# A change to a kernel

A Trainium2 kernel in raw Bass. Each change is traced through the code before it is run; then its result is given, and at the end why.

## The inputs

From the reference program:

~~~python
D_MODEL = 1024
BATCH = 1
SEQ = 512
DEPTH = 2
HEAD_DIM = 64
ATTN_W = D_MODEL // 2
N_Q_HEADS = ATTN_W // HEAD_DIM
N_KV_HEADS = N_Q_HEADS // 4
GQA_GROUP = N_Q_HEADS // N_KV_HEADS
KV_W = N_KV_HEADS * HEAD_DIM
CONV_W = D_MODEL // 4
CONV_HEADS = CONV_W // HEAD_DIM
CONV_K = 3
FFT_W = D_MODEL // 4
FFT_GROUP_DIM = 64
FFT_GROUPS = FFT_W // FFT_GROUP_DIM
MIX_W = ATTN_W + CONV_W + FFT_W
IN_SIZES = (ATTN_W, KV_W, KV_W, ATTN_W, CONV_W, CONV_W, CONV_W, CONV_W, FFT_W, FFT_W)
IN_W = sum(IN_SIZES)
GRID_W = 64
ROPE_THETA = 10000.0
ROPE_HALF = HEAD_DIM // 2
Q_BLOCK = 128
RMS_EPS = 1e-6
LN_EPS = 1e-5
DEEPNORM_ALPHA = (2 * DEPTH) ** 0.25
DEEPNORM_BETA = (8 * DEPTH) ** -0.25
ADA_SCALE = 0.1
N_EVEN = (DEPTH + 1) // 2
N_ODD = DEPTH // 2
D_FF = 2816
FFN_RES = 0.5
NORM_EPS = 1e-6
CHUNK = 64
CONV_W_2 = 4
GLA_HEADS = 4
GLA_DK = 64
GLA_DV = 128
GLA_LORA = 16
GLA_GATE_NORM = 16.0
GLA_QK = GLA_HEADS * GLA_DK
GLA_V = GLA_HEADS * GLA_DV
GDN_HEADS = 4
GDN_DK = 128
def setup_inputs(seed=0):
    out = dict(first_inputs(seed))
    for name, value in second_inputs(seed + 1).items():
        if name != "x":
            out[name + "_2"] = value
    return out
def setup_inputs(seed=0):
    import zlib
    import numpy as np
    out = dict(_drawn_inputs(seed))
    spreads = {}
    factors = {'b_ada': 4.133,
     'q_gain': 8.0,
     'k_gain': 8.0,
     'rwkv_a0_2': 3.509,
     'rwkv_k_k_2': 12.143,
     'rwkv_ln_w_2': 2.96,
     'rwkv_ln_b_2': 6.693,
     'lru_ba_2': 64.0,
     'lru_bx_2': 45.066,
     'lru_conv_b_2': 3.206}
    for name, (base, spread) in spreads.items():
        noise = np.random.default_rng([zlib.crc32(name.encode()), seed]).standard_normal(out[name].shape)
        drawn = base * np.exp(spread * noise) if base else spread * noise
        out[name] = __import__('jax').numpy.asarray(drawn.astype(out[name].dtype))
    for name, factor in factors.items():
        out[name] = (out[name] * factor).astype(out[name].dtype)
    return out
~~~

## The kernel

This version passes the check below. Parts that the changes do not touch are left out, as marked.

~~~python
from contextlib import ExitStack
import numpy as np
import concourse.bass as bass
from concourse import mybir
F32 = mybir.dt.float32
F32R = mybir.dt.float32r
ALU = mybir.AluOpType
ACT = mybir.ActivationFunctionType
AX_X = mybir.AxisListType.X
P = 128
D = 1024
T = 512
KT = D // P
TT = T // P
DEPTH = 2
ALPHA = (2 * DEPTH) ** 0.25
CH = 64
NCH = T // CH
D_FF = 2816
FT = D_FF // P
HALVES = (12, 10)
SLOTS = 4
SPLIT = 2
UNIT = KT * P
LEVELS = 6
DECAY = float(np.exp(-0.5))
Q0, K0, V0, GA0, CU0, CB0, CC0, GC0, FU0, GF0, N_FIRST = 0, 4, 5, 6, 10, 12, 14, 16, 18, 20, 22
GQ0, GK0, GV0, GG0, SM0, DQ0, DK0, DV0, DZ0, N_EVEN = 0, 2, 4, 8, 12, 13, 17, 21, 25, 29
GLR_ROW, DA_ROW, DB_ROW, EG_ROW, ED_ROW = 0, 32, 64, 0, 96
R0, RK0, RV0, WA0, GL0, LX0, LY0, N_ODD = 0, 4, 8, 12, 13, 14, 18, 22
STREAM = []
# ... lines 32 to 44 left out
N_UNITS = _n - SPLIT
# ... lines 46 to 49 left out
WIDTH = {"k": UNIT, "d0": HALVES[0] // 2 * P, "d1": HALVES[1] // 2 * P}
VECS = [("c", 8), ("bada", 48), ("qg", 2), ("kg", 2), ("cw", 12), ("lng", 16), ("lnb", 16),
        ("nw", 96), ("lorab", 2), ("glan", 1), ("gdnconv", 48), ("alog", 1), ("dtb", 1), ("gdnn", 1),
        ("mu", 14), ("w0", 4), ("a0", 4), ("kk", 4), ("ka", 4), ("rk", 4), ("lnw", 4), ("lnbb", 4),
        ("lconv", 16), ("lconvb", 4), ("lba", 4), ("lbx", 4), ("lam", 4),
        ("eps6", 1), ("eps5", 1), ("epsg", 1), ("one", 1)]
VCOL, _n = {}, 0
for _name, _count in VECS:
    VCOL[_name] = _n
    _n += _count
NV = _n
CSTS = [("cos", T), ("sin", T), ("reset", T), ("ident", P), ("incl", P), ("strict", P),
# ... lines 62 to 68 left out
NC = _n
SMALLS = [("fmix", 2 * 2 * P), ("lora", 2 * P), ("wa2", 4 * P), ("g2", 4 * P), ("lwa", 4 * P), ("lwx", 4 * P)]
# ... lines 71 to 74 left out
NS = _n
def step_counter(name, sem, known, seen):
    count, inside = [0], []
    def signal(step=None):
        count[0] += 1
        if step is not None:
            assert (name, step) not in seen, step
            seen[name, step] = (count[0], 0, 1)
            inside.append(step)
        return sem, 1
    def so_far():
        return sem, count[0]
    def begin_loop():
        inside[:] = []
        return count[0]
    def end_loop(first, rounds):
        body = count[0] - first
        for step in inside:
            seen[name, step] = (seen[name, step][0], body, rounds)
        count[0] = first + body * rounds
    def done(*step, i=None, lag=0):
        first, body, rounds = known.get((name, step if len(step) > 1 else step[0]), (1000, 0, 1))
        if i is None:
            return sem, first + body * (rounds - 1)
        assert not known or first - lag * body > 0, step
        return sem, i * body + (first - lag * body)
    return signal, so_far, begin_loop, end_loop, done
def write_program(nc, known, x_in, w_k, w_d0, w_d1, w_ada, vec_in, cst_in, small_in, dft_in, out):
    with ExitStack() as ctx:
        def sb(name, shape, dt=F32):
            return ctx.enter_context(nc.sbuf_tensor(name, shape, dt))
        def sem(name):
            return ctx.enter_context(nc.semaphore(name))
        X = sb("residual", [P, KT, T])
        with nc.sbuf_tensor("work", [P, 48, T], F32) as BIG:
            pass
        HID = sb("hidden", [P, 24, T], F32R)
        sb("outputs", [P, 8, T])
        H = sb("normed", [P, 2 * KT, T], F32R)
        RING = sb("ring", [P, SLOTS, UNIT])
        WH = sb("weights_high", [P, SPLIT, UNIT], F32R)
        WL = sb("weights_low", [P, SPLIT, UNIT], F32R)
        CST = sb("constants", [P, NC])
        VEC = sb("vectors", [P, NV])
        SMALL = sb("small_weights", [P, NS])
        GATE = sb("silu_gate", [P, 4, T])
        RSTD = sb("rstd", [P, 2, T])
        MOD = sb("modulation", [P, 2, 24])
        STAT = sb("softmax_stats", [P, 4, 32])
        LRUV = sb("lru_vectors", [P, 16])
        STATE = sb("state", [P, 4 * P])
        PS = [ctx.enter_context(nc.psum_tensor(f"bank{i}", [P, T], F32)) for i in range(8)]
# ... lines 127 to 136 left out
        pe_signal, pe_so_far, pe_begin_loop, pe_end_loop, pe_done = step_counter("pe", sem("pe_steps"), known, seen)
        act_signal, act_so_far, act_begin_loop, act_end_loop, act_done = step_counter("act", sem("act_steps"), known, seen)
        dve_signal, dve_so_far, dve_begin_loop, dve_end_loop, dve_done = step_counter("dve", sem("dve_steps"), known, seen)
        def v(name, j=0):
            return VEC[:, VCOL[name] + j:VCOL[name] + j + 1]
        def cst(name, a=0, b=None):
            c, n = CCOL[name]
            return CST[:, c + a:c + (n if b is None else b)]
        def tile(i):
            return BIG[:, i, :]
        def by_tt(ap):
            return ap.rearrange("p (t c) -> p t c", t=TT)
        def by_chunk(ap):
            return ap.rearrange("p (n c) -> p n c", c=CH)
        def mask4(name):
            return cst(name).unsqueeze(1).broadcast_to([P, TT, P])
        def mask_chunks(name):
            return cst(name + "c").unsqueeze(1).broadcast_to([P, 4, CH])
        def col(tt, w=P):
            return slice(tt * w, tt * w + w)
        def loaded(u, i=None):
            value = 16 * (u // SLOTS + 1)
            return w_loaded[u % SLOTS], value if i is None else i * 16 + value
        def units(sem, u, i=None):
            return sem, u + 1 if i is None else i * SLOTS + (u + 1)
# ... lines 162 to 166 left out
        def token_major(name):
            if name in ("first0", "first1"):
                return V0, V0 + 1
            if name == "mix0":
                return GV0, GV0 + 4
            return 0, 0
# ... lines 173 to 185 left out
        def v4(name):
            return VEC[:, VCOL[name]:VCOL[name] + 4]
        Y_FIRST = [0, 1, 2, 3, 10, 11, 18, 19]
        Y_MIX = [[44, 45, 46, 47, 25, 26, 27, 28], [44, 45, 46, 47, 0, 1, 2, 3]]
        GATT = [29, 30, 33, 34]
        HSQ = {"gla": [35, 36, 41, 42], "gdn": [0, 1, 2, 3]}
        def gla_state(j, c):
            return tile(37 + 2 * j + (c - 1) // 4)[:, col((c - 1) % 4)]
        INV = {"gdn": ([tile(i) for i in (17, 18, 19, 20)], [tile(i) for i in (41, 42, 43, 24)],
                       [tile(i) for i in (4, 5, 6, 7)], [tile(21), tile(12)], [tile(22), tile(23)]),
               "rwkv": tuple([tile(i)[:, 0:256], tile(i)[:, 256:512]] for i in (33, 34, 35, 40, 41))}
        RT = {"a": tile(22), "v": tile(23), "bd": tile(12), "kd": tile(32), "z": tile(43), "w": tile(40),
              "aak": tile(42), "rb": tile(33), "rk": tile(34)}
        def hc(h):
            return slice((h % 2) * 256 + h // 2 * 64, (h % 2) * 256 + h // 2 * 64 + 64)
        block = ctx.enter_context(nc.Block())
        @block.sync
        def _(sp):
            sp.dma_start(CST[:], cst_in).then_inc(consts_in, 16)
            sp.dma_start(VEC[:], vec_in).then_inc(consts_in, 16)
            sp.dma_start(X[:], x_in).then_inc(consts_in, 16)
            sp.dma_start(SMALL[:], small_in).then_inc(consts_in, 16)
            for q in range(6):
                if q >= 3:
                    sp.wait_ge(*pe_done("mod", q - 3))
                sp.dma_start(BIG[:, 16 * (q % 3):16 * (q % 3) + 16, :], w_ada[q]).then_inc(ada_in[q % 3], 16)
            views = {"k": w_k.rearrange("u p n -> p u n"), "d0": w_d0.rearrange("u p n -> p u n"),
                     "d1": w_d1.rearrange("u p n -> p u n")}
            def load(name, kind, j, i=None):
                u = UNIT0[name] + j
                at = IN_ARRAY[name] + j
                if u >= SLOTS:
                    sp.wait_ge(*units(unit_split, u - SLOTS, i))
                where = at if i is None else i * SLOTS + at
                sp.dma_start(RING[:, u % SLOTS:u % SLOTS + 1, 0:WIDTH[kind]],
                             views[kind][:, bass.ds(where, 1), :]).then_inc(w_loaded[u % SLOTS], 16)
            for name, count, kind in STREAM:
                peeled = SLOTS if name == "first0" else 0
                for j in range(peeled):
                    load(name, kind, j)
                groups = (count - peeled) // SLOTS
                if groups:
                    with sp.Fori(0, groups, 1) as i:
                        for j in range(SLOTS):
                            load(name, kind, peeled + j, i)
                for j in range(peeled + groups * SLOTS, count):
                    load(name, kind, j)
            sp.wait_ge(*dve_done("x", "end"))
            sp.dma_start(out, X[:]).then_inc(out_stored, 16)
            sp.wait_ge(out_stored, 16)
        @block.gpsimd
        def _(pool):
            for l in range(DEPTH):
                pool.wait_ge(tile_copied, COPIED[f"first{l}"] + N_FIRST)
                pool.dma_start(BIG[:, 34:42, :], dft_in).then_inc(dft_in_s, 16)
        @block.tensor
        def _(pe):
            def mm(o, lhsT, rhs, start=True, stop=True):
                return pe.matmul(o, lhsT, rhs, start=start, stop=stop, skip_group_check=True)
            def step(ins, *name):
                ins.then_inc(*pe_signal(name if len(name) > 1 else name[0]))
            def drain(ins):
                ins.then_inc(*pe_signal())
                pe.wait_ge(*pe_so_far())
            def modulation(q):
                pe.wait_ge(ada_in[q % 3], 16 * (q // 3 + 1))
                for u in range(8):
                    for k in range(KT):
                        w = BIG[:, 16 * (q % 3) + 2 * u + k // 4, col(k % 4)]
                        ins = mm(PS[7][:, 8 * q + u:8 * q + u + 1], w, v("c", k), start=(k == 0), stop=(k == KT - 1))
                step(ins, "mod", q)
            def product(o, wh, wl, h, low, start, stop):
                mm(o, wh, h, start=start, stop=False)
                mm(o, wh, low, start=False, stop=False)
                return mm(o, wl, h, start=False, stop=stop)
            def project(name):
                def unit(j, i, is_tm):
                    u, c = UNIT0[name] + j, COPIED[name] + j
                    pe.wait_ge(*units(unit_split, u, i))
                    if c >= 4:
                        pe.wait_ge(tile_copied, c - 3 if i is None else i * SLOTS + (c - 3))
                    wh, wl, bank = WH[:, u % SPLIT, :], WL[:, u % SPLIT, :], PS[c % 4]
                    if is_tm:
                        for tt in range(TT):
                            for k in range(KT):
                                ins = product(bank[:, col(tt)], H[:, k, col(tt)], H[:, KT + k, col(tt)],
                                              wh[:, col(k)], wl[:, col(k)], k == 0, k == KT - 1)
                    else:
                        for k in range(KT):
                            ins = product(bank[:], wh[:, col(k)], wl[:, col(k)], H[:, k, :], H[:, KT + k, :],
                                          k == 0, k == KT - 1)
                    ins.then_inc(unit_used, 1)
                pe.wait_ge(*dve_done("h", name))
                for at, groups, width, is_tm in segments(name):
                    if groups > 1:
                        with pe.Fori(0, groups, 1) as i:
                            for j in range(width):
                                unit(at + j, i, is_tm)
                    else:
                        for j in range(width):
                            unit(at + j, None, is_tm)
            def mean_over_features(norm, what, source, bank, after):
                for k in range(KT):
                    pe.wait_ge(*after(k))
                    ins = mm(bank[:], cst("onesD"), source(k), start=(k == 0), stop=(k == KT - 1))
                step(ins, what, norm)
            def mean_square(norm):
                mean_over_features(norm, "ms", lambda k: tile(k), PS[7], lambda k: act_done("sq", norm, k))
            def layer_norm(norm, after):
                mean_over_features(norm, "mean", lambda k: X[:, k, :], PS[6], lambda k: after)
                mean_square(norm)
# ... lines 297 to 303 left out
                def scores(w):
                    hh, qt = w // 4, w % 4
                    t, s = hh // 2, 64 * (hh % 2)
                    if w == 0:
                        pe.wait_ge(*dve_done("rope", l, 4))
                    if w >= 2:
                        pe.wait_ge(*act_done("exp", l, w - 2))
                    step(mm(PS[w % 2][:], tile(Q0 + t)[s:s + 64, col(qt)], tile(K0)[s:s + 64, :]), "score", l, w)
                def turn(w):
                    hh, qt = w // 4, w % 4
                    pe.wait_ge(*dve_done("probs", l, w))
                    if w >= 2:
                        pe.wait_ge(*act_done("pT", l, w - 2))
                    for st in range(TT):
                        ins = pe.transpose(PS[2 + w % 2][:, col(st)], tile(22 + w % 2)[:, col(st)], cst("ident"))
                    step(ins, "turned", l, w)
                def values(hh):
                    t, s, pt = hh // 2, 64 * (hh % 2), 24 + 4 * (hh % 2)
                    pe.wait_ge(*act_done("pT", l, 4 * hh + 3))
                    if t >= 2 and s == 0:
                        pe.wait_ge(*dve_done("yattn", l, t - 2))
                    for st in range(TT):
                        ins = mm(PS[4 + t % 2][s:s + 64, :], tile(V0)[:, st * P + s:st * P + s + 64],
                                 tile(pt + st), start=(st == 0), stop=(st == TT - 1))
                    step(ins, "attn", l, hh)
# ... lines 329 to 384 left out
            def head_norms(m):
                for h in range(4):
                    pe.wait_ge(*act_done("hsq", m, h))
                    step(mm(PS[h][:], cst("ones128"), tile(HSQ[m][h])), "hms", m, h)
# ... lines 389 to 391 left out
                def blocks(o, left, right):
                    if m[0] == "gdn":
                        for tt in range(TT):
                            ins = mm(o[:, col(tt)], left[:, col(tt)], right[:, col(tt)])
                    else:
                        for r in (slice(0, CH), slice(CH, P)):
                            for j in range(4):
                                ins = mm(o[r, col(j, CH)], left[r, col(j, CH)], right[r, col(j, CH)])
                    return ins
                def nx(q):
                    pe.wait_ge(*dve_done("nT", m, q))
                    step(blocks(PS[3 * (q % 2)], nts[q % 2], xs[q % len(lt)]), "nx", m, q)
# ... lines 404 to 520 left out
            def lru():
                for j in range(4):
                    pe.wait_ge(*dve_done("lconv", j))
                    mm(PS[j][:], SMALL[:, SCOL["lwa"] + j * P:SCOL["lwa"] + (j + 1) * P], tile(22 + j))
                    step(mm(PS[4 + j][:], SMALL[:, SCOL["lwx"] + j * P:SCOL["lwx"] + (j + 1) * P], tile(22 + j)),
                         "lgate", j)
# ... lines 527 to 549 left out
                    def pairs(bank, left, right):
                        for c in (2 * tt, 2 * tt + 1):
                            r = CH * (c % 2)
                            for h in range(8):
                                j, s = h // 2, 64 * (h % 2)
                                ins = mm(PS[bank + h % 2][r:r + CH, col(j, CH)], tile(left + j)[s:s + 64, col(c, CH)],
                                         tile(right + j)[s:s + 64, col(c, CH)])
                        return ins
# ... lines 558 to 608 left out
                                ins = mm(PS[1][s:s + 64, col(j, 64)], RT["kd"][r, hc(h)], RT["v"][r, hc(h)],
                                         start=False, stop=True)
                            step(ins, "rupd", c)
                        for h in range(8):
                            j, s = h // 2, 64 * (h % 2)
                            y = PS[2][s:s + 64, j * P + CH * odd:j * P + CH * odd + CH]
                            mm(y, RT["z"][r, hc(h)], RT["rb"][r, hc(h)], start=(s not in started), stop=False)
                            started.add(s)
                            ins = mm(y, RT["v"][r, hc(h)], RT["rk"][r, hc(h)], start=False, stop=(odd == 1))
                        drain(ins)
                    step(mm(PS[5][0:1, 0:1], cst("ident")[:, 0:1], cst("ident")[:, 0:1]), "ry", tt)
                pe.wait_ge(*act_done("ry", TT - 1))
                for j in range(4):
                    step(mm(PS[j][:], cst("blk64"), tile(j)), "gmean", j)
                for j in range(4):
                    pe.wait_ge(*act_done("gsq", j))
                    step(mm(PS[4 + j][:], cst("blk64"), tile(22 + j)), "gvar", j)
                for j in range(4):
                    pe.wait_ge(*dve_done("gcentred", j))
                    step(mm(PS[j][:], SMALL[:, SCOL["g2"] + j * P:SCOL["g2"] + (j + 1) * P], tile(GL0)), "gout", j)
            pe.wait_ge(consts_in, 64)
            for q in range(6):
                modulation(q)
            for l in range(DEPTH):
                layer_norm(("ln", l), dve_done("x", "first", l - 1) if l else (consts_in, 64))
                project(f"first{l}")
                rope_and_attention(l)
                fourier(l)
                project(f"firstout{l}")
                layer_norm(("pln", l), dve_done("res", l))
            for i in range(DEPTH):
                mean_square(("pre", f"{i}0"))
                ffn(f"{i}0")
                mean_square(("pre", f"mix{i}"))
                project(f"mix{i}")
                if i % 2 == 0:
                    linear_attention()
                    delta_rule()
                else:
                    lru()
                    rwkv()
                project(f"mixout{i}")
                mean_square(("post", f"mix{i}"))
                mean_square(("pre", f"{i}1"))
                ffn(f"{i}1")
        @block.scalar
        def _(act):
            def a(o, i, func, *name, bias=0.0, scale=1.0, chain=True, accum=None):
                extra = {} if accum is None else {"accum_out": accum}
                ins = nc.scalar.activation(o, i, func, bias=bias, scale=scale, **extra)
                ins.then_inc(*act_signal((name if len(name) > 1 else name[0]) if name else None))
                if chain:
                    act.wait_ge(*act_so_far())
            def squares(norm, source, after):
                for k in range(KT):
                    act.wait_ge(*after(k))
                    a(tile(k), source(k), ACT.Square, "sq", norm, k, chain=False)
                act.wait_ge(*pe_done("ms", norm))
                a(RSTD[:, 0, :], PS[7][:], ACT.Sqrt, "sd", norm, bias=v("eps5" if norm[0] in ("ln", "pln") else "eps6"))
            def high(u, i=None):
                act.wait_ge(*loaded(u, i))
                if u >= SPLIT:
                    act.wait_ge(*units(unit_used, u - SPLIT, i))
                nc.scalar.activation(WH[:, u % SPLIT, :], RING[:, u % SLOTS, :], ACT.Copy).then_inc(unit_high, 1)
            def split_tiles(name, source, after=None):
                for k in range(KT):
                    act.wait_ge(*(after or dve_done("t", name, k)))
                    a(H[:, k, :], source(k), ACT.Copy, "t", name, k, chain=False)
            def project(name, dest):
                def unit(j, i):
                    c = COPIED[name] + j
                    high(UNIT0[name] + j + SPLIT, i)
                    at = dest + j if i is None else i * SLOTS + (dest + j)
                    nc.scalar.activation(BIG[:, bass.ds(at, 1), :], PS[c % 4][:].unsqueeze(1),
                                         ACT.Copy).then_inc(tile_copied, 1)
                for at, groups, width, _ in segments(name):
                    if groups > 1:
                        with act.Fori(0, groups, 1) as i:
                            for j in range(width):
                                unit(at + j, i)
                    else:
                        for j in range(width):
                            unit(at + j, None)
                count = dict((n, c) for n, c, _ in STREAM)[name]
                act.wait_ge(tile_copied, COPIED[name] + count)
            def rope_and_attention(l):
# ... lines 695 to 699 left out
                for t0, n in ((GA0, 4), (GC0, 2), (GF0, 2)):
                    a(BIG[:, t0:t0 + n, :], BIG[:, t0:t0 + n, :], ACT.Silu, "gates", l, t0)
                for w in range(33):
                    if w < 32:
# ... lines 704 to 708 left out
                    if w:
# ... lines 710 to 714 left out
                        pt = 24 + 4 * (hh % 2)
                        a(BIG[:, pt:pt + 4, col(u % 4)], by_tt(PS[2 + u % 2][:]), ACT.Copy, "pT", l, u, chain=False)
            def fourier(l):
                act.wait_ge(*pe_done("fmix", l))
                a(tile(24), PS[6][:], ACT.Copy, "fmix", l, chain=False)
                for tt in range(TT):
                    act.wait_ge(*pe_done("ft", l, tt))
                    a(tile(25 + tt), PS[tt][:], ACT.Copy, "ft", l, tt, chain=False)
            def ffn(f):
                for q, half in enumerate(HALVES):
                    up, down = UNIT0[f"ffn{f}{q}"], UNIT0[f"down{f}{q}"]
                    first = act_begin_loop()
                    with act.Fori(0, half // 2, 1) as i:
                        for j in range(2):
                            high(up + 2 * j + SPLIT, i)
                            act.wait_ge(*dve_done("gated", f, q, j, i=i, lag=1))
                            a(GATE[:, j, :], PS[2 * j][:], ACT.Silu, "silu", f, q, j, chain=False)
                            high(up + 2 * j + 1 + SPLIT, i)
                            act.wait_ge(*dve_done("gated", f, q, j, i=i))
                            a(HID[:, bass.ds(i * 2 + j, 1), :], GATE[:, 2 + j:3 + j, :], ACT.Copy, "hidden", f, q, j,
                              chain=False)
                    act_end_loop(first, half // 2)
                    first = act_begin_loop()
                    with act.Fori(0, KT // 2, 1) as i:
                        for j in range(2):
                            high(down + 2 * j + SPLIT, i)
                            high(down + 2 * j + 1 + SPLIT, i)
                            if q == 0:
                                a(BIG[:, bass.ds(i * 2 + (24 + j), 1), :], PS[4 + j][:].unsqueeze(1), ACT.Copy,
                                  "downed", f, q, j, chain=False)
                    act_end_loop(first, KT // 2)
                squares(("post", f), lambda k: tile(24 + k), lambda k: dve_done("downed", f, 1, 1))
            def head_norms(m, bank):
                for h in range(4):
                    act.wait_ge(*pe_done("o", m, h))
                    a(tile(HSQ[m][h]), PS[bank + h][:], ACT.Square, "hsq", m, h, chain=False)
                for h in range(4):
                    act.wait_ge(*pe_done("hms", m, h))
                    a(tile(HSQ[m][h]), PS[h][:], ACT.Sqrt, "hsd", m, h, bias=v("eps6"), chain=False)
            def invert(m):
                lt, _, _, _, ps = INV[m[0]]
                for q in range(LEVELS * len(lt)):
                    act.wait_ge(*pe_done("nx", m, q))
                    a(ps[q % 2], PS[3 * (q % 2)][:, 0:ps[0].shape[1]], ACT.Copy, "nx", m, q, chain=False)
            def softplus_part(o, x):
                a(o, x, ACT.Abs)
                a(o, o, ACT.Exp, scale=-1.0)
            def linear_attention():
# ... lines 763 to 766 left out
                for j in range(2):
                    a(tile(31 + j), tile(31 + j), ACT.Ln, "lsig", j, bias=v("one"))
                for j in range(2):
                    act.wait_ge(*dve_done("dl", j))
                    a(tile(35 + j), tile(31 + j), ACT.Exp, scale=1 / 16)
                    a(tile(29 + j), tile(31 + j), ACT.Exp, scale=-1 / 16)
                    a(tile(33 + j), tile(33 + j), ACT.Exp, "gexp", j, scale=1 / 16)
                a(BIG[:, GG0:GG0 + 4, :], BIG[:, GG0:GG0 + 4, :], ACT.Silu, "ggate")
                for j in range(2):
                    act.wait_ge(*pe_done("kdT", j))
                    a(tile(31 + j), PS[2 + j][:], ACT.Copy, "kdT", j)
                head_norms("gla", 4)
            def delta_rule():
                for t in range(12):
                    act.wait_ge(*dve_done("dconv", t))
                    a(tile(t), tile(t), ACT.Silu, "dconv", t)
                a(BIG[:, DZ0:DZ0 + 4, :], BIG[:, DZ0:DZ0 + 4, :], ACT.Silu, "zgate")
                for t in range(8):
                    a(tile(13 + t), tile(t), ACT.Square, "l2sq", t, chain=False)
# ... lines 786 to 788 left out
                a(STAT[g, 0, 0:1], v("alog")[g], ACT.Exp)
                a(tile(21)[g], tile(21)[g], ACT.Ln, "dsp", bias=v("one")[g])
                act.wait_ge(*dve_done("rows0"))
                a(tile(22)[b], tile(SM0)[b], ACT.Sigmoid, "beta")
# ... lines 793 to 848 left out
            def rwkv():
# ... lines 850 to 870 left out
                for tt in range(TT):
# ... lines 872 to 885 left out
                    act.wait_ge(*pe_done("ry", tt))
                    a(BIG[:, 0:4, col(tt)], by_tt(PS[2][:]), ACT.Copy, "ry", tt)
                for j in range(4):
                    act.wait_ge(*dve_done("gcentred", j))
# ... lines 890 to 926 left out
        def _(dve):
            ve = nc.vector
            def d(ins, *name, chain=True):
                ins.then_inc(*dve_signal((name if len(name) > 1 else name[0]) if name else None))
                if chain:
                    dve.wait_ge(*dve_so_far())
            def stt(o, a, s, b, op0, op1):
                return ve.scalar_tensor_tensor(out=o, in0=a, scalar=s, in1=b, op0=op0, op1=op1)
            def reciprocal_std(norm):
                dve.wait_ge(*act_done("sd", norm))
                d(ve.reciprocal(RSTD[:, 1, :], RSTD[:, 0, :]))
            def low(u, i=None):
                dve.wait_ge(*units(unit_high, u, i))
                if u >= SPLIT:
                    dve.wait_ge(*units(unit_used, u - SPLIT, i))
                ve.tensor_tensor(WL[:, u % SPLIT, :], RING[:, u % SLOTS, :], WH[:, u % SPLIT, :].bitcast(F32),
                                 ALU.subtract).then_inc(unit_split, 1)
            def lows(name):
                count = dict((n, c) for n, c, _ in STREAM)[name]
                u, groups = UNIT0[name] + SPLIT, count // SLOTS
                if groups:
                    with dve.Fori(0, groups, 1) as i:
                        for j in range(SLOTS):
                            low(u + j, i)
                for j in range(groups * SLOTS, count):
                    low(u + j)
            def split_tiles(name, source):
                for k in range(KT):
                    dve.wait_ge(*act_done("t", name, k))
                    d(ve.tensor_tensor(H[:, KT + k, :], source(k), H[:, k, :].bitcast(F32), ALU.subtract),
                      *(("h", name) if k == KT - 1 else ()), chain=(k == 3))
            def layer_norm(norm, l, first):
                dve.wait_ge(*pe_done("mean", norm))
                for k in range(KT):
                    d(ve.tensor_tensor(tile(8 + k), X[:, k, :], PS[6][:], ALU.subtract), "xc", norm, k, chain=False)
                reciprocal_std(norm)
                for k in range(KT):
                    if first:
                        d(ve.tensor_tensor(tile(8 + k), tile(8 + k), RSTD[:, 1, :], ALU.mult))
                        d(ve.tensor_scalar(tile(8 + k), tile(8 + k), MOD[:, l, 8 + k:9 + k], MOD[:, l, k:k + 1],
                                           ALU.mult, ALU.add), "t", f"first{l}", k)
                    else:
                        d(stt(X[:, k, :], tile(8 + k), v("lng", 8 * l + k), RSTD[:, 1, :], ALU.mult, ALU.mult))
                        d(ve.tensor_scalar(X[:, k, :], X[:, k, :], v("lnb", 8 * l + k), None, ALU.add),
                          *(("x", "first", l) if k == KT - 1 else ()))
                if first:
                    split_tiles(f"first{l}", lambda k: tile(8 + k))
            def pre_norm(name, w):
                reciprocal_std(("pre", name))
                for k in range(KT):
                    d(stt(tile(8 + k), X[:, k, :], v("nw", w * 8 + k), RSTD[:, 1, :], ALU.mult, ALU.mult),
                      "t", name, k, chain=(k == KT - 1))
                split_tiles(name, lambda k: tile(8 + k))
            def post_norm(name, w, factor):
                reciprocal_std(("post", name))
                for k in range(KT):
                    d(stt(tile(24 + k), tile(24 + k), v("nw", w * 8 + k), RSTD[:, 1, :], ALU.mult, ALU.mult))
                    d(stt(X[:, k, :], tile(24 + k), factor, X[:, k, :], ALU.mult, ALU.add),
                      *(("x", name) if k == KT - 1 else ()), chain=(k == KT - 1))
            def modulation():
                dve.wait_ge(consts_in, 64)
                dve.wait_ge(*pe_done("mod", 5))
                d(ve.tensor_tensor(MOD[:].rearrange("p l n -> p (l n)"), PS[7][:, 0:48],
                                   VEC[:, VCOL["bada"]:VCOL["bada"] + 48], ALU.add))
                d(ve.tensor_scalar(MOD[:, :, 8:24], MOD[:, :, 8:24], 1.0, None, ALU.add))
            def rope_and_attention(l):
                dve.wait_ge(tile_copied, COPIED[f"first{l}"] + N_FIRST)
                for t in range(5):
                    dve.wait_ge(*act_done("rsd", l, t))
                    d(ve.reciprocal(tile(22 + t), tile(22 + t)))
                    gain = v("kg", l) if t == K0 else v("qg", l)
                    d(stt(tile(t), tile(t), gain, tile(22 + t), ALU.mult, ALU.mult), "rn", l, t)
                for t in range(5):
                    dve.wait_ge(*pe_done("rot", l, t))
                    d(ve.tensor_tensor(tile(22 + t), PS[t][:], cst("sin"), ALU.mult))
                    d(ve.tensor_tensor(tile(t), tile(t), cst("cos"), ALU.mult))
                    d(ve.tensor_tensor(tile(t), tile(t), tile(22 + t), ALU.add), "rope", l, t)
                for w in range(34):
                    if w < 32:
                        dve.wait_ge(*pe_done("score", l, w))
                        d(ve.reduce_max(STAT[:, 0, w:w + 1], PS[w % 2][:], AX_X))
                        d(ve.tensor_scalar(STAT[:, 1, w:w + 1], STAT[:, 0, w:w + 1], -0.125, None, ALU.mult),
                          "negmax", l, w, chain=False)
                    if 1 <= w <= 32:
                        u = w - 1
# ... lines 1012 to 1021 left out
            def short_conv(l):
                for j in range(2):
                    u, y, w = tile(32 + j), tile(Y_FIRST[4 + j]), 6 * l + j
                    d(ve.tensor_tensor(u, tile(CC0 + j), tile(CU0 + j), ALU.mult))
                    d(ve.tensor_scalar(y, u, v("cw", w + 2), None, ALU.mult))
                    d(stt(y[:, 1:T], u[:, 0:T - 1], v("cw", w), y[:, 1:T], ALU.mult, ALU.add))
                    d(stt(y[:, 0:T - 1], u[:, 1:T], v("cw", w + 4), y[:, 0:T - 1], ALU.mult, ALU.add))
                    d(ve.tensor_tensor(y, y, tile(CB0 + j), ALU.mult))
                    d(ve.tensor_tensor(y, y, tile(GC0 + j), ALU.mult))
            def residual(l):
                dve.wait_ge(tile_copied, COPIED[f"firstout{l}"] + KT)
                for k in range(KT):
                    d(ve.tensor_scalar(tile(24 + k), tile(24 + k), MOD[:, l, 16 + k:17 + k], None, ALU.mult))
                    d(stt(X[:, k, :], X[:, k, :], ALPHA, tile(24 + k), ALU.mult, ALU.add),
                      *(("res", l) if k == KT - 1 else ()), chain=(k == KT - 1))
            def ffn(f):
                for q, half in enumerate(HALVES):
                    up, down = UNIT0[f"ffn{f}{q}"], UNIT0[f"down{f}{q}"]
                    first = dve_begin_loop()
                    with dve.Fori(0, half // 2, 1) as i:
                        for j in range(2):
# ... lines 1043 to 1045 left out
                            dve.wait_ge(*act_done("hidden", f, q, j, i=i, lag=1))
                            d(ve.tensor_tensor(GATE[:, 2 + j, :], GATE[:, j, :], PS[2 * j + 1][:], ALU.mult),
                              "gated", f, q, j, chain=False)
                            dve.wait_ge(*act_done("hidden", f, q, j, i=i))
                            dve.wait_ge(*dve_done("gated", f, q, j, i=i))
                            d(ve.tensor_tensor(HID[:, bass.ds(i * 2 + (12 + j), 1), :], GATE[:, 2 + j:3 + j, :],
                                               HID[:, bass.ds(i * 2 + j, 1), :].bitcast(F32), ALU.subtract),
                              "hidden", f, q, j, chain=False)
                    dve_end_loop(first, half // 2)
                    first = dve_begin_loop()
                    with dve.Fori(0, KT // 2, 1) as i:
                        for j in range(2):
                            low(down + 2 * j + SPLIT, i)
                            low(down + 2 * j + 1 + SPLIT, i)
                            if q == 1:
                                at = bass.ds(i * 2 + (24 + j), 1)
                                d(ve.tensor_tensor(BIG[:, at, :], PS[4 + j][:].unsqueeze(1), BIG[:, at, :], ALU.add),
                                  "downed", f, q, j, chain=False)
                    dve_end_loop(first, KT // 2)
            def head_norms(m, bank, ys, gain, gate0):
                for h in range(4):
                    dve.wait_ge(*act_done("hsd", m, h))
                    r = tile(HSQ[m][h])
                    d(ve.reciprocal(r, r))
                    d(stt(r, PS[bank + h][:], gain, r, ALU.mult, ALU.mult))
                    d(ve.tensor_tensor(tile(ys[h]), r, tile(gate0 + h), ALU.mult), "yh", m, h)
# ... lines 1072 to 1075 left out
                def mask(name):
                    return mask4(name) if m[0] == "gdn" else mask_chunks(name)
                def by4(ap):
                    return ap.rearrange("p (t c) -> p t c", t=4)
# ... lines 1080 to 1082 left out
                def update(q):
                    h, bank = q % b, 3 * (q % 2)
                    dve.wait_ge(*pe_done("xnx", m, q))
                    if q < n - b:
                        d(ve.tensor_tensor(xs[h], xs[h], PS[bank + 1][:, 0:width], ALU.subtract), chain=False)
                    d(ve.tensor_tensor(xts[h], xts[h], PS[bank + 2][:, 0:width], ALU.subtract),
                      *(("inv", m) if q == n - 1 else ()))
# ... lines 1090 to 1231 left out
            def rwkv():
                n = LX0
                d(ve.tensor_tensor(BIG[:, 22:22 + n, 1:T], BIG[:, 0:n, 0:T - 1], BIG[:, 0:n, 1:T], ALU.subtract),
                  chain=False)
                d(ve.tensor_scalar(BIG[:, 22:22 + n, 0:1], BIG[:, 0:n, 0:1], -1.0, None, ALU.mult))
                for t in (WA0, GL0, *range(WA0)):
                    d(stt(tile(t), tile(22 + t), v("mu", t), tile(t), ALU.mult, ALU.add), "shift", t)
# ... lines 1239 to 1271 left out
                    def masked(o, bank, name, sign=None):
                        for g in range(2):
                            o4 = o[:, 256 * g:256 * g + 256].rearrange("p (j c) -> p j c", j=4)
                            x4 = PS[bank + g][:, 0:256].rearrange("p (j c) -> p j c", j=4)
                            if sign is None:
                                ins = ve.tensor_tensor(o4, x4, mask_chunks(name), ALU.mult)
                            else:
                                ins = stt(o4, x4, sign, mask_chunks(name), ALU.mult, ALU.mult)
                            if g == 0:
                                d(ins, chain=False)
                        return ins
# ... lines 1283 to 1297 left out
                                  *(("ruc", c) if g else ()), chain=bool(g))
                        else:
                            d(ve.memset(STAT[:, 3, 0:1], 0.0), "ruc", c)
                        if c < NCH - 1:
                            dve.wait_ge(*pe_done("rupd", c))
                            if c == 0:
                                d(ve.tensor_copy(STATE[:, 0:256], PS[1][:, 0:256]), "rstate", c)
                            else:
                                for j in range(4):
                                    d(stt(STATE[:, col(j, 64)], STATE[:, col(j, 64)],
                                          STAT[:, 2, 8 * j + c:8 * j + c + 1], PS[1][:, col(j, 64)],
                                          ALU.mult, ALU.add), *(("rstate", c) if j == 3 else ()), chain=(j == 3))
                for j in range(4):
                    dve.wait_ge(*pe_done("gmean", j))
                    dve.wait_ge(*act_done("ry", TT - 1))
                    d(ve.tensor_tensor(tile(j), tile(j), PS[j][:], ALU.subtract), "gcentred", j, chain=False)
                for j in range(4):
                    dve.wait_ge(*act_done("gsd", j))
                    d(ve.reciprocal(tile(22 + j), tile(22 + j)))
                    d(stt(tile(j), tile(j), v("lnw", j), tile(22 + j), ALU.mult, ALU.mult))
                    d(stt(tile(j), tile(j), v("lnbb", j), tile(14 + j), ALU.add, ALU.add))
                    dve.wait_ge(*pe_done("gout", j))
                    d(ve.tensor_tensor(tile(j), tile(j), PS[j][:], ALU.mult), "t", "mixout1", 4 + j)
            for u in range(SPLIT):
                low(u)
            modulation()
            for l in range(DEPTH):
                layer_norm(("ln", l), l, True)
                lows(f"first{l}")
                rope_and_attention(l)
                short_conv(l)
                for j in range(2):
                    dve.wait_ge(*pe_done("four", l, j))
                    d(ve.tensor_tensor(tile(Y_FIRST[6 + j]), PS[4 + j][:], tile(GF0 + j), ALU.mult), "four", l, j)
                split_tiles(f"firstout{l}", lambda k: tile(Y_FIRST[k]))
                lows(f"firstout{l}")
                residual(l)
                layer_norm(("pln", l), l, False)
            for i in range(DEPTH):
                pre_norm(f"{i}0", 6 * i)
                ffn(f"{i}0")
                post_norm(f"{i}0", 6 * i + 1, 0.5)
                pre_norm(f"mix{i}", 6 * i + 2)
                lows(f"mix{i}")
                if i % 2 == 0:
                    linear_attention()
                    delta_rule()
                else:
                    lru()
# ... lines 1347 to 1355 left out
    return seen
def _units(w, k_tiles=KT):
    k, n = w.shape
    return w.reshape(k_tiles, P, n // P, P).transpose(2, 1, 0, 3).reshape(n // P, P, k_tiles * P)
def _columns(a):
    return a.reshape(-1, P).T
def _heads_order():
    return np.concatenate([np.arange(h * 64, h * 64 + 64) for t in range(4) for h in (t, 4 + t)])
def _weights(a):
    heads, k_units, down0, down1 = _heads_order(), [], [], []
    for l in range(DEPTH):
        w = a["w_in"][l]
        k_units.append(_units(np.concatenate([w[:, heads], w[:, 512:768], w[:, 768 + heads], w[:, 1280:]], 1)))
        w = a["w_out"][l]
        k_units.append(_units(np.concatenate([w[heads], w[512:]], 0)))
    def ffn(i, j):
        at = 0
        for half, down in zip(HALVES, (down0, down1)):
            f = slice(at * P, (at + half) * P)
            g, u = _units(a["ffn_w_gate_2"][i, j][:, f]), _units(a["ffn_w_up_2"][i, j][:, f])
            k_units.append(np.stack([g, u], 1).reshape(2 * half, P, UNIT))
            w = a["ffn_w_down_2"][i, j][f].reshape(2, half // 2, P, KT, P)
            down.append(w.transpose(3, 0, 2, 1, 4).reshape(2 * KT, P, half // 2 * P))
            at += half
    for i in range(DEPTH):
        ffn(i, 0)
        if i % 2 == 0:
            w = a["even_w_in_2"][i // 2]
            small = np.zeros((D, P), w.dtype)
            small[:, GLR_ROW:GLR_ROW + 16] = w[:, 1536:1552]
            small[:, DA_ROW:DA_ROW + 4] = w[:, 3600:3604]
            small[:, DB_ROW:DB_ROW + 4] = w[:, 3604:3608]
            k_units.append(_units(np.concatenate([w[:, :1536], small, w[:, 1552:3600]], 1)))
            k_units.append(_units(a["even_w_out_2"][i // 2]))
        else:
            k_units.append(_units(a["odd_w_in_2"][i // 2]))
            w = a["odd_w_out_2"][i // 2]
            k_units.append(_units(np.concatenate([w[512:], w[:512]], 0)))
        ffn(i, 1)
    k_units.append(k_units[0][:SPLIT])
    return np.concatenate(k_units), np.concatenate(down0), np.concatenate(down1)
def _vectors(a):
    dt = a["x"].dtype
    out = np.zeros((P, NV), dt)
    def put(name, x, rows=slice(None)):
        out[rows, VCOL[name]:VCOL[name] + x.shape[1]] = x
# ... lines 1402 to 1415 left out
    for name, key in (("mu", "rwkv_mu"), ("w0", "rwkv_w0"), ("a0", "rwkv_a0"), ("kk", "rwkv_k_k"), ("ka", "rwkv_k_a"),
                      ("rk", "rwkv_r_k"), ("lnw", "rwkv_ln_w"), ("lnbb", "rwkv_ln_b"), ("lconv", "lru_conv_w"),
                      ("lconvb", "lru_conv_b"), ("lba", "lru_ba"), ("lbx", "lru_bx"), ("lam", "lru_lambda")):
        put(name, _columns(a[key + "_2"]))
    for name, value in (("eps6", 1e-6), ("eps5", 1e-5), ("epsg", 64e-5), ("one", 1.0)):
        out[:, VCOL[name]] = value
    return out
# ... lines 1423 to 1440 left out
def _constants():
    f32 = np.float32
    out = np.zeros((P, NC), f32)
    def put(name, x):
        c, n = CCOL[name]
        out[:, c:c + n] = x
    half = 32
    inv_freq = (f32(1.0) / (f32(10000.0) ** (np.arange(0, half, 2, dtype=f32) / f32(half)))).astype(f32)
    row, column = np.arange(T) // 64, np.arange(T) % 64
    p = np.arange(P)
    position = np.where((p % 64 < half)[:, None], row, column).astype(f32)
    angle = position * inv_freq[p % 16][:, None]
    put("cos", np.cos(angle))
    put("sin", np.sin(angle))
    perm = np.zeros((P, P), f32)
    first = p % 32 < 16
    perm[p[first] + 16, p[first]] = -1.0
    perm[p[~first] - 16, p[~first]] = 1.0
    put("perm", perm)
    put("reset", (np.arange(T) % CH != 0).astype(f32))
    key, query = p[:, None], p[None, :]
    same = key // CH == query // CH
    put("ident", np.eye(P))
    put("incl", same & (query >= key))
    put("strict", same & (query > key))
    for b in range(LEVELS):
        w = 1 << b
        put(f"lev{b}", (key // (2 * w) == query // (2 * w)) & (key // w % 2 == 0) & (query // w % 2 == 1))
    for name in ("ident", "incl", "strict", *[f"lev{b}" for b in range(LEVELS)]):
        c = CCOL[name][0]
        block = out[0:CH, c:c + CH]
        put(name + "c", np.concatenate([block, block], 0))
    put("onesD", 1.0 / D)
    put("ones128", 1.0 / P)
    put("ones1", 1.0)
    put("blk1", (key // 64 == query // 64))
    put("blk64", (key // 64 == query // 64) / 64.0)
    for h in range(4):
        c = CCOL["sel"][0] + h * P
        out[DA_ROW + h, c:c + P] = 1.0
        out[DB_ROW + h, c:c + P] = 1.0
    d = np.arange(64)
    turn = 2 * np.pi * ((d[:, None] * d[None, :]) % 64) / 64
    for name, m in (("c64", np.cos(turn)), ("s64", np.sin(turn))):
        put(name, np.kron(np.eye(2), m))
    t = np.arange(T)
    turn = 2 * np.pi * ((t[:, None] * t[None, :]) % T) / T
    scale = 1.0 / np.sqrt(T * 64.0)
    dft = np.stack([np.cos(turn) * scale, -np.sin(turn) * scale])
    dft = dft.reshape(2, TT, P, T).transpose(2, 0, 1, 3).reshape(P, 2 * TT, T)
    return out, dft.astype(f32)
def kernel(**inputs):
    import numpy as _np
    import concourse.bacc as _bacc
    from concourse import mybir as _mybir
    from concourse.bass_utils import run_bass_kernel_spmd as _run
    a = {name: _np.asarray(x) for name, x in inputs.items()}
    w_k, w_d0, w_d1 = _weights(a)
    w_ada = np.stack([_units(w[:, q * D:q * D + D]).transpose(1, 0, 2).reshape(P, 16, T)
                      for w in a["w_ada"] for q in range(3)])
    constants, dft = _constants()
    x = a["x"][0].T.reshape(KT, P, T).transpose(1, 0, 2)
    arrays = {"x_in": x, "w_k": w_k, "w_d0": w_d0, "w_d1": w_d1, "w_ada": w_ada, "vec_in": _vectors(a), "cst_in": constants,
              "small_in": _small_weights(a), "dft_in": dft}
    arrays = {name: _np.ascontiguousarray(v) for name, v in arrays.items()}
    def program(known):
        nc = _bacc.Bacc("TRN2", target_bir_lowering=False, num_devices=1)
        args = [nc.dram_tensor(name, v.shape, _mybir.dt.from_np(v.dtype), kind="ExternalInput").ap()
                for name, v in arrays.items()]
        out = nc.dram_tensor("out_0_dram", (P, KT, T), _mybir.dt.from_np(_np.dtype("float32")),
                             kind="ExternalOutput").ap()
        return nc, write_program(nc, known, *args, out)
    _, known = program({})
    globals()["KNOWN"] = known
    nc, _ = program(known)
    r = _run(nc, [arrays], core_ids=[0])
    y = r.results[0]["out_0_dram"]
    return y.transpose(1, 0, 2).reshape(D, T).T.reshape(1, T, D)
~~~

## The check

Each version is built for the chip and then run in the instruction-level simulator with its race detector on. The run must end, and the outputs must be finite and agree with the reference within bounds. A version can fail by a data race, a semaphore race, a deadlock, NaN or inf, wrong values, a read of memory that it has not written, or a refusal by the build. The simulator fills memory that was never written with NaN and refuses most reads of bytes that still belong to an earlier tile.

## Change 1, to the kernel above

~~~diff
--- before.py
+++ after.py
@@ -207,7 +207,7 @@
             sp.dma_start(SMALL[:], small_in).then_inc(consts_in, 16)
             for q in range(6):
                 if q >= 3:
-                    sp.wait_ge(*pe_done("mod", q - 3))
+                    sp.wait_ge(*pe_done("modrow", q - 3))
                 sp.dma_start(BIG[:, 16 * (q % 3):16 * (q % 3) + 16, :], w_ada[q]).then_inc(ada_in[q % 3], 16)
             views = {"k": w_k.rearrange("u p n -> p u n"), "d0": w_d0.rearrange("u p n -> p u n"),
                      "d1": w_d1.rearrange("u p n -> p u n")}
@@ -249,10 +249,18 @@
                 pe.wait_ge(*pe_so_far())
             def modulation(q):
                 pe.wait_ge(ada_in[q % 3], 16 * (q // 3 + 1))
+                if q >= 3:
+                    pe.wait_ge(*dve_done("modrow", q - 3))
+                for side in range(2):
+                    for k in range(KT):
+                        ins = mm(PS[2 * (q % 3) + side][0:1, :], v("c", k), tile(16 * (q % 3) + 2 * k + side),
+                                 start=(k == 0), stop=(k == KT - 1))
+                step(ins, "modrow", q)
+            def modulation_columns(q):
+                pe.wait_ge(*dve_done("modrow", q))
                 for u in range(8):
-                    for k in range(KT):
-                        w = BIG[:, 16 * (q % 3) + 2 * u + k // 4, col(k % 4)]
-                        ins = mm(PS[7][:, 8 * q + u:8 * q + u + 1], w, v("c", k), start=(k == 0), stop=(k == KT - 1))
+                    row = GATE[0:1, 2 * (q % 2) + u // 4, col(u % 4)]
+                    ins = mm(PS[7][:, 8 * q + u:8 * q + u + 1], row, v("one")[0:1])
                 step(ins, "mod", q)
             def product(o, wh, wl, h, low, start, stop):
                 mm(o, wh, h, start=start, stop=False)
@@ -629,6 +637,9 @@
             pe.wait_ge(consts_in, 64)
             for q in range(6):
                 modulation(q)
+                if q:
+                    modulation_columns(q - 1)
+            modulation_columns(5)
             for l in range(DEPTH):
                 layer_norm(("ln", l), dve_done("x", "first", l - 1) if l else (consts_in, 64))
                 project(f"first{l}")
@@ -985,6 +996,13 @@
                       *(("x", name) if k == KT - 1 else ()), chain=(k == KT - 1))
             def modulation():
                 dve.wait_ge(consts_in, 64)
+                for q in range(6):
+                    dve.wait_ge(*pe_done("modrow", q))
+                    if q >= 2:
+                        dve.wait_ge(*pe_done("mod", q - 2))
+                    for side in range(2):
+                        d(ve.tensor_copy(GATE[0:1, 2 * (q % 2) + side, :], PS[2 * (q % 3) + side][0:1, :]),
+                          *(("modrow", q) if side else ()), chain=False)
                 dve.wait_ge(*pe_done("mod", 5))
                 d(ve.tensor_tensor(MOD[:].rearrange("p l n -> p (l n)"), PS[7][:, 0:48],
                                    VEC[:, VCOL["bada"]:VCOL["bada"] + 48], ALU.add))
@@ -1496,7 +1514,7 @@
     from concourse.bass_utils import run_bass_kernel_spmd as _run
     a = {name: _np.asarray(x) for name, x in inputs.items()}
     w_k, w_d0, w_d1 = _weights(a)
-    w_ada = np.stack([_units(w[:, q * D:q * D + D]).transpose(1, 0, 2).reshape(P, 16, T)
+    w_ada = np.stack([w[:, q * D:q * D + D].reshape(KT, P, 2, T).transpose(1, 0, 2, 3).reshape(P, 16, T)
                       for w in a["w_ada"] for q in range(3)])
     constants, dft = _constants()
     x = a["x"][0].T.reshape(KT, P, T).transpose(1, 0, 2)
~~~

### Trace

1. The diff, hunk by hunk.
   - SP: the reload of `w_ada` block q (q = 3..5, BIG tiles 16*(q%3)..+15) now waits on PE step "modrow" q-3 instead of "mod" q-3.
   - PE: `modulation(q)` now makes two [1,512] rows in banks 2*(q%3)+side, with a DVE wait from q = 3. A new `modulation_columns(q)` waits for DVE "modrow" q, reads GATE partition 0 and writes PS[7] columns 8q..8q+7.
   - PE main: columns run one q behind the rows, with `modulation_columns(5)` last.
   - DVE `modulation()`: six rounds of two copies, PS to GATE[0:1], in slots 2*(q%2)+side.
   - Host: `w_ada` is laid out as (P, KT, 2, T), flattened to 16 tiles.

2. Host layout against the PE index. `reshape(KT, P, 2, T).transpose(1, 0, 2, 3)` puts input feature k*128+p, output side*512+t, at partition p, tile 2k+side. PE reads `tile(16 * (q % 3) + 2 * k + side)` against `v("c", k)`. For q=4, k=3, side=1 that is tile 16+7=23, inside block 16..31. The values agree, and 16 tiles cover k=7, side=1 at index 15.

3. Legality of the row matmul. lhsT is [128,1] and rhs [128,512], so the output is [1,512] fp32, one full 2 KiB bank. An M of 1 already occurs in `mm(PS[5][0:1, 0:1], cst("ident")[:, 0:1], ...)`. Side 0 and side 1 accumulate in different banks, so the starting matmul of one cannot clear the other's bits.

4. Legality of the column matmul. `row = GATE[0:1, 2 * (q % 2) + u // 4, col(u % 4)]` is [1,128] and `v("one")[0:1]` is [1,1] holding 1.0, so the output is [128,1]. u=5 reads slot side 1, columns 128..255, which is output feature 512+128+p = 5*128+p, as column 8q+5 needs. Only partition 0 of GATE is read, and DVE writes it. Each column is a single start matmul. The Trainium skill's PSUM page says a start matmul clears written bits and not data, so earlier PS[7] columns survive.

5. Reuse of PSUM banks. q=0 uses banks 0,1; q=1 uses 2,3; q=2 uses 4,5; q=3 returns to 0,1 after `pe.wait_ge(*dve_done("modrow", q - 3))`, which is the second copy's count and so includes both copies. The last copies are awaited by `modulation_columns(5)` before layer norm and projection reuse any bank. PS[7] is read by DVE only after "mod" 5. No collision is found.

6. Reuse of GATE slots. The q=2 copies overwrite the q=0 slots after `pe_done("mod", 0)`, whose increment sits on the last column matmul. The PE page has matmuls complete in program order, so all eight reads precede the overwrite. The q=5 copies similarly wait for "mod" 3.

7. Reload of BIG. Block 3 overwrites tiles 0..15 after "modrow" 0, attached to the last of 16 matmuls reading that block. All readers are finished, so the data hazard is closed.

8. The new dependence PE on DVE. Previously PE's modulation waited only on `ada_in`; now it needs DVE progress. Does DVE reach its copies early enough? The printed DVE main begins:
   `for u in range(SPLIT): low(u)` and then `modulation()`.
   So low(0) and low(1) precede every copy. low(0) executes `dve.wait_ge(*units(unit_high, 0, None))`, that is unit_high >= 1.

9. Who raises unit_high. It is incremented by ACT's `high(u)`, which first does `act.wait_ge(*loaded(u, i))`: w_loaded[0] >= 16 for u=0. The printed code increments w_loaded only in SP's `load`. The gpsimd block is printed whole and only loads `dft_in`. ACT's opening calls are left out, but `high` as printed cannot get past its wait earlier.

10. When SP reaches `load`. The SP block is printed without a gap: four constant DMAs, six ada DMAs, then the STREAM loop. Ring loads for first0 follow the q=5 ada DMA in the same instruction stream. That DMA needs `sp.wait_ge(*pe_done("modrow", 2))`.

11. When PE produces "modrow" 2. Running the PE loop by hand:
    - q=0: waits ada_in[0] >= 16, rows into banks 0,1, step "modrow" 0 (PE count 1).
    - q=1: waits ada_in[1] >= 16, rows into banks 2,3, step "modrow" 1 (count 2). Then `modulation_columns(0)` begins with `pe.wait_ge(*dve_done("modrow", 0))`.
    - q=2: comes only after that wait is passed; "modrow" 2 would be count 4, after "mod" 0 at count 3.

12. SP meanwhile: ada 0, 1, 2 issue freely; q=3 waits for count 1, passes; q=4 waits for count 2, passes; q=5 waits for count 4. PE stands at count 2.

13. Closing the chain. PE at columns(0) needs DVE's "modrow" 0 copies. DVE is at low(0) and needs unit_high >= 1. ACT needs w_loaded[0] = 16. SP needs "modrow" 2 from PE. That is a ring PE -> DVE -> ACT -> SP -> PE with no outside increment.

14. Could an engine bypass its wait? Each wait stands in its own engine's instruction stream ahead of the needed work: SP's ring loads after the q=5 wait, DVE's copies after low, PE's row 2 after columns(0). The pull-ahead the Trainium skill describes on TensorE covers weight loads, not matmuls, which stay in order. In the old version the ring was absent, since PE's `modulation` held no DVE wait, so SP finished all ada blocks and proceeded to the weights.

15. Could `step_counter` or known counts alter it? `step_counter` is printed from signal to done, and `done` for a plain step returns its first count. "modrow" on DVE has its own sequence, counts 1 and 2 for q=0; low uses unit_split and does not advance the dve counter. No earlier increment can satisfy the wait for 2.

16. Weighing. Arithmetic, layout, bank reuse, GATE reuse and operand shapes hold. The circular wait is certain on every schedule and is met during modulation, before any output. The forecast is a hang: PE stuck at `modulation_columns(0)`, SP at the sixth ada load, DVE at low(0), ACT at its first weight unit.

Verdict before the run: it deadlocks (chance of passing: 3 in 100).

### Result

The version deadlocked.

~~~text
DeadlockException: Deadlock detected!
simulate(): machine quiescent with 54 timeline(s) still parked — deadlock:
  core 0 I-12298: parked on SemWait { wait: SyncWait { sync_type: semaphore, id: 104, ant_name: Some("unit_high"), wait_mode: sem_ge_imm, wait_value: Some(1), wait_reg: None }, receive_overhead_ns: 7 }
  core 0 I-1255: parked on SemWait { wait: SyncWait { sync_type: semaphore, id: 110, ant_name: Some("tile_copied"), wait_mode: sem_ge_imm, wait_value: Some(22), wait_reg: None }, receive_overhead_ns: 8 }
  core 0 I-1296: parked on SemWait { wait: SyncWait { sync_type: semaphore, id: 116, ant_name: Some("dve_steps"), wait_mode: sem_ge_imm, wait_value: Some(2), wait_reg: None }, receive_overhead_ns: 29 }
[cut]
~~~

## Trying a fix

Step 13 found this ring. `unit_high` at 1 is DVE in `low(0)`; `dve_steps` at 2 is PE in `modulation_columns(0)`; `tile_copied` at 22 is the pool's idle wait. The message is then cut. DVE must make the "modrow" copies before it waits for weights.

~~~diff
--- before.py
+++ after.py
@@ -1337,7 +1337,7 @@
                     dve.wait_ge(*pe_done("gout", j))
                     d(ve.tensor_tensor(tile(j), tile(j), PS[j][:], ALU.mult), "t", "mixout1", 4 + j)
+            modulation()
             for u in range(SPLIT):
                 low(u)
-            modulation()
             for l in range(DEPTH):
                 layer_norm(("ln", l), l, True)
~~~

With `modulation()` first, the copies need only constants, ada blocks and PE steps, so "modrow" 2 arrives and SP reaches the ring loads. `low(0)` and `low(1)` still precede `lows("first0")`, and `unit_split` keeps its order. SP can load four units before it needs a split. The remaining risk is a fault in the row and column products that the hang hid, or a left-out ACT line that needs an early split; both look small. Chance of passing: 90 in 100.

The patched version passed the check.

The run confirms that the hang is gone and that no further fault shows in the simulator; the patched version was not run on a chip. The patch cures the ring and keeps the whole change. It gives up the overlap of `low(0)` and `low(1)` with modulation. "DVE must make the "modrow" copies before it waits for weights" is too strong: SP could instead issue the four peeled loads of `first0`, which wait on nothing, before the ada loads. That order was not run, and it rests on ACT's left-out opening calls reaching `high(0)` and `high(1)` without waiting on the modulation.

## Why change 1 failed

The rule that decides it, from the code, is that a wait holds back everything later on its own queue. In the passing kernel the same DVE order was harmless because PE's `modulation` waited only on `ada_in`, so SP reached its ring loads without DVE. A chip would likely hang too: the Trainium skill's page on debugging hangs lists unsatisfiable semaphore waits as a cause.

The trace in hindsight. Step 8 decided it by asking whether DVE could reach its copies, and steps 9 to 13 closed the ring. Step 9 notes that ACT's opening calls are left out but rests on the printed `high`, and the run's parked DVE wait fits. The patched version's pass also bears out, in the simulator, what steps 2 to 7 closed: the host layout, the [1,512] and [128,1] products, bank reuse, GATE reuse and the reload of BIG.

To carry over. When a change makes one engine wait for work on another, list what that second engine's queue waits on before reaching that work, and follow each wait back through loads issued by a queue that itself waits on the first engine.
